# A change to a kernel

A Trainium2 kernel in raw Bass. Each change is traced through the code before it is run; then its result is given, and at the end why.

## The inputs

From the reference program:

~~~python
D_MODEL = 1024
BATCH = 1
SEQ = 1024
DEPTH = 2
GLA_HEADS = 4
GLA_DK = 32
GLA_DV = 64
GLA_RANK = 16
GLA_GATE_TEMP = 16.0
DIFF_HEADS = 4
DIFF_HD = 64
DIFF_DV = 2 * DIFF_HD
HGRN_HEADS = 4
HGRN_DK = 64
HGRN_DV = 64
CHUNK = 16
Q_BLOCK = 128
ROPE_THETA = 10000.0
EPS = 1e-6
F_FLOOR = 1e-30
GLA_W = GLA_HEADS * GLA_DV
DIFF_W = DIFF_HEADS * DIFF_DV
HGRN_W = HGRN_HEADS * HGRN_DV
MIX_W = GLA_W + DIFF_W + HGRN_W
IN_SIZES = (
    GLA_HEADS * GLA_DK, GLA_HEADS * GLA_DK, GLA_W, GLA_W, GLA_RANK, GLA_RANK,
    DIFF_HEADS * 2 * DIFF_HD, DIFF_HEADS * 2 * DIFF_HD, DIFF_W, DIFF_W,
    HGRN_HEADS * HGRN_DK, HGRN_HEADS * HGRN_DK, HGRN_HEADS * HGRN_DK, HGRN_W, HGRN_W,
)
IN_W = sum(IN_SIZES)
DEPTH_2 = 1
CHUNK_2 = 64
PLE_DIM = 256
D_MIX = D_MODEL
D_CONV = D_MIX // 2
D_LRU = D_MIX - D_CONV
CONV_HEADS = 8
LRU_HEADS = 8
LRU_HEAD_DIM = D_LRU // LRU_HEADS
CONV_WIDTH = 31
LRU_CONV_WIDTH = 4
LRU_C = 8.0
N_GROUPS = 4
EXPERTS_PER_GROUP = 8
TOP_K = 2
def setup_inputs(seed=0):
    out = dict(first_inputs(seed))
    for name, value in second_inputs(seed + 1).items():
        if name != "x":
            out[name + "_2"] = value
    return out
def setup_inputs(seed=0):
    import zlib
    import numpy as np
    out = dict(_drawn_inputs(seed))
    spreads = {}
    factors = {'conv_dw_b_2': 3.787,
     'conv_ln_g_2': 3.069,
     'conv_ln_b_2': 5.168,
     'lru_b_r_2': 46.23,
     'lru_b_i_2': 29.845,
     'b_group_2': 5.073,
     'b_expert_2': 5.536,
     'g_ple_2': 8.0,
     'g_ple_proj_2': 3.886}
    for name, (base, spread) in spreads.items():
        noise = np.random.default_rng([zlib.crc32(name.encode()), seed]).standard_normal(out[name].shape)
        drawn = base * np.exp(spread * noise) if base else spread * noise
        out[name] = __import__('jax').numpy.asarray(drawn.astype(out[name].dtype))
    for name, factor in factors.items():
        out[name] = (out[name] * factor).astype(out[name].dtype)
    return out
~~~

## The kernel

This version passes the check below. Parts that the changes do not touch are left out, as marked.

~~~python
from contextlib import ExitStack
import math
import numpy as np
import concourse.bass as bass
from concourse import mybir
F32 = mybir.dt.float32
I32 = mybir.dt.int32
U32 = mybir.dt.uint32
ALU = mybir.AluOpType
ACT = mybir.ActivationFunctionType
AX = mybir.AxisListType
P = 128
# ... lines 13 to 47 left out
    def wait(self, n=None):
# ... lines 49 to 209 left out
        for part in (*between[u], *at_end[u], *after_out[u], after_norm[u]):
# ... lines 211 to 306 left out
        def project(b, part=None):
# ... lines 308 to 1216 left out
                        dve.wait_ge(s_post, 16)
                    nc.vector.scalar_tensor_tensor(z[:, t % 2, :], z[:, t % 2, :], rstd[:, t:t + 1], post[:],
                                                   ALU.mult, ALU.mult).then_inc(s_z1, 1)
                    dve.wait_ge(s_z1, t + 1)
                    dve.wait_ge(s_x[t % 2], 16 * (t // 2 + 1))
                    nc.vector.tensor_tensor(z[:, t % 2, :], z[:, t % 2, :], xt[:, t % 2, :], ALU.add).then_inc(s_z2, 1)
            if front:
                for t in range(2, TT):
                    front.turned(dve, t)
                    if t + 2 < TT:
                        dve.wait_ge(s_nr, t + 3)
                        front.norm(dve, t + 2)
                front.lambdas(dve, junk)
def bass_stack(nc, d, roots):
    x_all = nc.dram_tensor("x_layers", [DEPTH + 1, SEQ, D], F32, kind="Internal").ap()
    y_dram = nc.dram_tensor("mixed", [KT, P, SEQ], F32, kind="Internal").ap()
    with ExitStack() as ctx:
        sb = lambda name, shape, dt=F32: ctx.enter_context(nc.sbuf_tensor(name, shape, dt))
        K = sb("consts", [P, K_N])
        s_k = ctx.enter_context(nc.semaphore("consts_in"))
        all_cols = sb("cols", [P, DEPTH, C_N])
        all_rows = sb("rows", [P, DEPTH, S_N])
        s_id = ctx.enter_context(nc.semaphore("identity_in"))
        def first_params(sp):
            sp.dma_start(K[:, K_NH:K_N], d["consts"][:, K_NH:K_N]).then_inc(s_id, 16)
            sp.dma_start(K[:, 0:K_H], d["consts"][:, 0:K_H]).then_inc(s_id, 16)
            sp.dma_start(all_cols[:], d["cols"].rearrange("o p n -> p o n")).then_inc(s_id, 16)
        def more_params(sp):
            for l in range(DEPTH):
                sp.dma_start(all_rows[:, l, :], d["rows"][l:l + 1, R_LQ:R_N].broadcast_to([P, S_N])).then_inc(s_k, 16)
            sp.dma_start(K[:, K_H:K_NH], d["consts"][:, K_H:K_NH]).then_inc(s_k, 16)
        def w_in(l, off, width):
            return d["w_in"][l, :, off:off + width].rearrange("(k p) n -> p k n", p=P)
        sides = [sb(f"side{l}", [P, KT, SEQ]) for l in range(2)]
        smalls = [sb(f"small{l}", [P, 16]) for l in range(DEPTH)]
        vt, gt = sb("da_v", [P, TT, 512]), sb("da_g", [P, TT, 512])
        qk01 = sb("da_qk01", [P, 2, 2, SEQ])
        wt = sb("gs_w", [P, SCAN_RING, KT, P])
        x_in = d["x"].rearrange("b s d -> (b s) d")
        x_of = lambda n: (lambda t: (x_all[n] if n else x_in)[t * P:(t + 1) * P, :])
        tags = ["uv"[l] + "_" for l in range(DEPTH)]
        sems = [[] for l in range(DEPTH)]
        def semaphore(l, name):
            sems[l].append(nc.alloc_semaphore(name=tags[l] + name))
            return sems[l][-1]
        s_w = [[semaphore(l, f"gs_w{i}") for i in range(SCAN_RING)] for l in range(DEPTH)]
        def first_loads(l):
            def load(sp):
                for i, (name, off, w) in enumerate(SCAN_LOADS[:SCAN_RING]):
                    sp.dma_start(wt[:, i, :, 0:w], w_in(l, off, w)).then_inc(s_w[l][i], 16)
            return load
        for l in range(DEPTH):
            tag = tags[l]
            S = lambda name, l=l: semaphore(l, name)
            hT, other = sides[l % 2], sides[1 - l % 2]
            def front_of(n):
                cols, rows = all_cols[:, n], all_rows[:, n]
                return lambda *at: NextFront(nc, S, tags[n], sides[n % 2], cols[:, C_PRE:C_PRE + 8], K, w_in(n, DV, 512),
                                             rows, cols, vt, smalls[n], first_loads(n), roots[:, n - 1], x_of(n), *at)
            with ExitStack() as sctx:
                cols, rows = all_cols[:, l], all_rows[:, l]
                if l == 0:
                    layer_front(nc, S, tag, x_of(l), cols[:, C_PRE:C_PRE + 8], hT, K, w_in(l, DV, 512), rows, cols, vt, smalls[l],
                                first_loads(l), (first_params, more_params, s_id, s_k), None)
                scans = gated_scans(nc, S, sctx, tag, l, w_in, lambda l: d["wa2"][l], wt, s_w[l], hT, other,
                                    vt, gt, qk01, y_dram, K, cols)
                layer_attend(nc, S, sctx, tag, scans, lambda j: w_in(l, (DQ, DK)[j] + 256, 256),
                             d["w_out"][l].rearrange("(k p) n -> p k n", p=P), x_of(l), x_of(l + 1),
                             hT, vt, gt, qk01, smalls[l], y_dram, d["rows"][l:l + 1, R_POST:R_POST + D].broadcast_to([P, D]), K, roots[:, l],
                             front_of(l + 1) if l + 1 < DEPTH else None)
            nc.all_engine_barrier()
            nc.clear_and_free_semaphores(sems[l])
            nc.all_engine_barrier()
        return x_all
D_CONV = 512
CT = D_CONV // P
CONV_W, LRU_W, LRU_C = 31, 4, 8.0
N_GROUPS, PER_GROUP = 4, 8
N_EXP = N_GROUPS * PER_GROUP
D_EXP = 512
# ... lines 1297 to 1304 stand in the diff
N_SLOTS = (N_PASS + N_OVER) * P
BIG = 1e30
(C2_MIX, C2_CW, C2_CB, C2_LG, C2_LB, C2_LW, C2_LCB, C2_BR, C2_BI, C2_LAM, C2_PLE, C2_N) = (
    0, 8, 132, 136, 140, 144, 160, 164, 168, 172, 176, 184)
ARENA = 20 * 2048
A_Y = CT * (CONV_W - 1 + SEQ) + CT * (LRU_W - 1 + SEQ)
A_X = A_Y + 2 * CT * SEQ
R2_FFN, R2_B, R2_PLE, R2_PROJ, R2_FIN, R2_N = 0, 1024, 1060, 2084, 3108, 4132
(K2_ONE, K2_MEAN, K2_TRI, K2_REV, K2_REVG, K2_E, K2_O, K2_TOK, K2_EPS, K2_REVC, K2_EC, K2_BASE, K2_CAP, K2_ERM, K2_I, K2_THR, K2_N) = (
    0, 128, 256, 384, 416, 420, 452, 468, 476, 477, 478, 479, 607, 735, 863, 991, 991 + N_SLOTS // P + 1)
def mixer(nc, S, arena, x_tile, w_dram, wr_dram, w_out_dram, hT, K, K2, cols, params, roots, zero, clear_extra):
    column = dict(v=0, g=D_CONV, x=2 * D_CONV, l=3 * D_CONV)
    order = [(n, column[n[0]] + P * int(n[1]))
             for n in "g0 v0 g1 v1 g2 v2 g3 v3 x0 x1 x2 x3 l0 l1 l2 l3".split()]
    items = [n for n, _ in order]
    tiles = list(range(CT))
    halves = lambda *names: [(n, f) for n in names for f in range(2)]
    gates = [("w", j, w, f) for j in tiles for w in range(2) for f in range(2)]
    uses = ([("g0", 0), ("v0", 0), ("g0", 1), ("v0", 1)] + halves(*items[2:12]) + [("mean", f) for f in range(2)] + halves("l0") + [("var", f) for f in range(2)]
            + gates + halves("l1", "l2", "l3"))
    use_no = {b: n for n, b in enumerate(uses)}
    POOL_TILE = 1
    PAD = CONV_W - 1
    with ExitStack() as ctx:
        sb = lambda name, shape, dt=F32: ctx.enter_context(nc.sbuf_tensor(name, shape, dt))
        taken = [0]
        def take(*shape):
            n = math.prod(shape)
            flat = arena[:, taken[0]:taken[0] + n]
            taken[0] += n
            if len(shape) == 1:
                return flat
            if len(shape) == 2:
                return flat.rearrange("p (a b) -> p a b", b=shape[1])
            return flat.rearrange("p (a b c) -> p a b c", b=shape[1], c=shape[2])
        ub = take(CT, PAD + SEQ)
        xb = take(CT, LRU_W - 1 + SEQ)
        cb, gl = take(CT, SEQ), take(CT, SEQ)
        wt = take(4, KT * P).rearrange("p a (k n) -> p a k n", n=P)
        wri = take(2, CT, P)
        sg = take(2, HALF)
        scratch = take(4, SEQ)
        th, prod = scratch, scratch[:, 0:3]
        xr = take(CT, SEQ)
        sd = take(SEQ)
        ria = take(2 * CT, SEQ)
        ra, ia = ria[:, 0:CT], ria[:, CT:2 * CT]
        xt, xn = ria, xr
        w_out = arena[:, 0:KT * D]
        sp_ = sb("mx_sp", [P, 6, CT])
        pp = [ctx.enter_context(nc.psum_tensor(f"mx_p{i}", [P, HALF], F32)) for i in range(4)]
        pc = ctx.enter_context(nc.psum_tensor("mx_pc", [P, 2, SEQ], F32))
        p_t = pc.rearrange("p a (k n) -> p a k n", n=P)
        s_w = [S(f"mx_w{i}") for i in range(4)]
        s_x = [S(f"mx_x{t}") for t in range(TT)]
        (s_kb, s_cols, s_k2, s_zero, xn_dve, xn_act, x_turned, h_ready) = (
            S("mx_" + n) for n in ("kb", "co", "k2", "ze", "xd", "xa", "xt", "hr"))
        s_wri, s_clear, s_c, s_pc = S("mx_wri"), S("mx_clear"), S("mx_chain"), S("mx_pool")
        proj_done = Signal(S("mx_proj"), [b for b in uses if b[0] in items])
        act_read = Signal(S("mx_ar"), [b for b in uses if b[0] in items and b[0][0] != "v"])
        u_ready = Signal(S("mx_ur"), [b for b in uses if b[0][0] == "v" and b[0] in items])
        conv_done = Signal(S("mx_cv"), [j for j in tiles if j != POOL_TILE])
        s_pconv, s_prod = S("mx_pv"), S("mx_prod")
        c_ready = Signal(S("mx_cr"), [0, 2, 1, 3])
        s_mu, s_cen, s_sq, s_var, s_sd, s_nrm = (S("mx_mu"), S("mx_cen"), S("mx_sq"), S("mx_var"), S("mx_sd"), S("mx_nrm"))
        y_conv, y_lru, s_wo = S("mx_yc"), S("mx_yl"), S("mx_wo")
        lconv, xr_ready = Signal(S("mx_lc"), tiles), Signal(S("mx_xr"), tiles)
        gate_sum, gate_read = Signal(S("mx_gs"), gates), Signal(S("mx_gr"), gates)
        s_sp, s_nl, s_th, s_a, s_rt, s_ix = S("mx_sp"), S("mx_nl"), S("mx_th"), S("mx_a"), S("mx_rt"), S("mx_ix")
        half = lambda ap, f: ap[:, f * HALF:(f + 1) * HALF]
        bank = lambda b: pp[use_no[b] % 4]
        conv_col = lambda tap, j: cols[:, C2_CW + tap * CT + j:C2_CW + tap * CT + j + 1]
        conv_out = {0: pc[:, 0], 2: pc[:, 1], 3: pc[:, 0]}
        short_out = lambda j: pc[:, (j + 1) % 2]
        ident = K[:, 0:P]
        def normed(pe, t):
            pe.wait_ge((xn_dve, xn_act)[t % 2], t // 2 + 1)
        def bank_free(pe, b):
            n = use_no[b] - 4
            if n < 0:
# ... lines 1385 to 1722 left out
def project_route(nc, S, ctx, first_half, second_half, embed_space, y_of, w_out, in_row, banks, x_tile, x3_dram, hf_dram, wr_dram, p_dram, w_ple, em_dram,
# ... lines 1724 to 1774 left out
    NB, NK = N_SLOTS // P, 2 * TT
    past, in_block, which, at = take(NK, NB + 1), take(NK, NB), G("which", NK), G("at", NK)
# ... lines 1777 to 1787 left out
        for to, at in ((gain, R2_FFN), (bias, R2_B)):
# ... lines 1789 to 1941 left out
    def vector(dve):
# ... lines 1943 to 2013 left out
        c.link(V.tensor_scalar(nb[:], nb[:], float(N_PASS), float(P), ALU.add, ALU.mult))
# ... lines 2015 to 2050 left out
def expert_passes():
    units = [(n, r) for n, r in enumerate(RANK_ORDER) for _ in range(RANK_UNITS[r])]
    passes = []
    for b in range(N_PASS):
# ... lines 2055 to 2082 left out
def experts(nc, S, arena, w1, w3, w2, hf_dram, y_slots, R, idx, K, K2, y_of, w_out, ahead, routing):
# ... lines 2084 to 2091 left out
    with ExitStack() as ctx:
# ... lines 2093 to 2109 left out
        s_g, s_o = [S("ex_g0"), S("ex_g1")], [S("ex_o0"), S("ex_o1")]
# ... lines 2111 to 2121 left out
        with nc.Block() as block:
            @block.sync
            def _(sp):
# ... lines 2125 to 2127 left out
                for i, (n, j, p) in enumerate(loads):
                    if n not in ids:
                        r = RANK_ORDER[n]
# ... lines 2131 to 2154 left out
            def _(pool):
# ... lines 2156 to 2165 left out
                for b in range(2, N_PASS):
                    gather(b)
            @block.tensor
            def _(pe):
                def arrived(n, j, p):
                    i = at[n, j, p]
                    pe.wait_ge(s_ring[i % NR], 16 * (i // NR + 1))
                def turn_x(b):
                    pe.wait_ge(s_g[b % 2], 16 * (b // 2 + 1))
                    if b:
                        pe.wait_ge(x_read, b)
                    for k in range(KT):
                        last = nc.tensor.transpose(p_x[:, k, :], xe[:, b % 2, k * P:(k + 1) * P], ident)
                    last.then_inc(x_turned, 1)
                def first(b):
                    pe.wait_ge(x_read, b + 1)
                    if b:
                        pe.wait_ge(h_mul, b)
                    for j, ps in enumerate((p_1, p_3)):
                        for k in range(KT):
                            if k % 4 == 0:
                                for n in sorted({n for n, _, _ in passes[b]}):
                                    arrived(n, j, k // 4)
                            for n, c, width in passes[b]:
                                last = nc.tensor.matmul(ps[c:c + width, :], xT[:, b % 2, k, c:c + width], w13(n, j, k),
                                                        start=(k == 0), stop=(k == KT - 1))
                            if k % 4 == 3:
                                last.then_inc(h_part, 1)
                def turn_h(b):
                    pe.wait_ge(h_mul, b + 1)
                    if b:
                        pe.wait_ge(h_read, b)
                    for k in range(FT):
                        last = nc.tensor.transpose(p_t[:, k, :], hid[:, k * P:(k + 1) * P], ident)
                    last.then_inc(h_turned, 1)
                def second(b):
                    pe.wait_ge(h_read, b + 1)
                    if b:
                        pe.wait_ge(y_read, b)
                    for k in range(FT):
                        if k % 2 == 0:
                            for n in sorted({n for n, _, _ in passes[b]}):
                                arrived(n, 2, k // 2)
                        for f in range(2):
                            for n, c, width in passes[b]:
                                last = nc.tensor.matmul(p_y[c:c + width, f * HALF:(f + 1) * HALF], hidT[:, b % 2, k, c:c + width],
                                                        w2_(n, k, f), start=(k == 0), stop=(k == FT - 1))
                        if k % 2:
                            last.then_inc(y_part, 1)
                route.tensor(pe)
                turn_x(0)
                for b in range(N_PASS):
                    first(b)
                    if b + 1 < N_PASS:
                        turn_x(b + 1)
                    if b:
                        second(b - 1)
                    else:
                        route.embedded(pe)
                    turn_h(b)
                second(N_PASS - 1)
            @block.scalar
            def _(act):
                def copy_x(b):
                    act.wait_ge(x_turned, b + 1)
                    if b >= 2:
                        act.wait_ge(h_part, 4 * (b - 1))
                    nc.scalar.activation(xT[:, b % 2], p_x[:], ACT.Copy).then_inc(x_read, 1)
                route.scalar(act, lambda act: copy_x(0))
                for b in range(N_PASS):
                    act.wait_ge(h_part, 4 * (b + 1))
                    if b:
                        act.wait_ge(h_mul, b)
                    nc.scalar.activation(sil[:], p_1[:], ACT.Silu).then_inc(h_act, 1)
                    if b + 1 < N_PASS:
                        copy_x(b + 1)
                    act.wait_ge(h_turned, b + 1)
                    if b >= 2:
                        act.wait_ge(y_part, 2 * (b - 1))
                    nc.scalar.activation(hidT[:, b % 2], p_t, ACT.Copy).then_inc(h_read, 1)
                    if b:
                        act.wait_ge(y_read, b)
                        act.dma_start(y_slots(b - 1), ye[:, (b - 1) % 2]).then_inc(s_o[(b - 1) % 2], 16)
                act.wait_ge(y_read, N_PASS)
                act.dma_start(y_slots(N_PASS - 1), ye[:, (N_PASS - 1) % 2]).then_inc(s_o[(N_PASS - 1) % 2], 16)
                for j in range(2):
                    act.wait_ge(s_o[j], 16 * N_PASS // 2)
            @block.vector
            def _(dve):
                route.vector(dve)
                for b in range(N_PASS):
                    dve.wait_ge(h_act, b + 1)
                    if b:
                        dve.wait_ge(h_turned, b)
                    nc.vector.tensor_tensor(hid[:].rearrange("p (k c) -> p k c", k=FT), by_part(p_3[:], FT), by_part(sil[:], FT),
                                            ALU.mult).then_inc(h_mul, 1)
                    if b:
                        dve.wait_ge(y_part, 2 * b)
                        if b >= 3:
                            dve.wait_ge(s_o[(b - 1) % 2], 16 * ((b - 1) // 2))
                        nc.vector.tensor_copy(ye[:, (b - 1) % 2], p_y[:]).then_inc(y_read, 1)
                dve.wait_ge(y_part, 2 * N_PASS)
                dve.wait_ge(s_o[(N_PASS - 1) % 2], 16 * ((N_PASS - 1) // 2))
                nc.vector.tensor_copy(ye[:, (N_PASS - 1) % 2], p_y[:]).then_inc(y_read, 1)
def extra_blocks(nc, S, arena, sems, w1, w3, w2, hf_dram, y_slots, idx, K, over):
    with ExitStack() as ctx:
        sb = lambda name, shape, dt=F32: ctx.enter_context(nc.sbuf_tensor(name, shape, dt))
        taken = [0]
        def take(n, inner=None):
            flat = arena[:, taken[0]:taken[0] + n]
            taken[0] += n
            return flat.rearrange("p (k n) -> p k n", n=inner) if inner else flat
        wa = [take(KT * D_EXP, D_EXP) for _ in range(2)]
        wb = take(FT * D, D)
        xe = take(D)
        xT = take(KT * P, P)
        sil, hid = take(D_EXP), take(D_EXP)
        hidT = take(FT * P, P)
        ye = take(D)
        col = sb("xb_i", [P, 1], I32)
        p_x = ctx.enter_context(nc.psum_tensor("xb_px", [P, KT, P], F32))
        p_1 = ctx.enter_context(nc.psum_tensor("xb_p1", [P, D_EXP], F32))
        p_3 = ctx.enter_context(nc.psum_tensor("xb_p3", [P, D_EXP], F32))
        p_t = ctx.enter_context(nc.psum_tensor("xb_pt", [P, FT, P], F32))
        p_y = ctx.enter_context(nc.psum_tensor("xb_py", [P, D], F32))
        first_sem = len(sems)
        s_w = [S("xb_w1"), S("xb_w3"), S("xb_w2")]
        s_i, s_t, s_r, s_h, s_a, s_m, s_y, s_e, s_o = (S("xb_i"), S("xb_t"), S("xb_r"), S("xb_h"),
                                                            S("xb_a"), S("xb_m"), S("xb_y"), S("xb_e"), S("xb_o"))
        s_g = ctx.enter_context(nc.semaphore("xb_gathered"))
        ident = K[:, K_ID:K_ID + P]
        n_over = nc.values_load(over[0:1, 0:1], min_val=0, max_val=N_OVER)
        with nc.If(n_over > 0):
            with nc.Fori(0, N_OVER) as o:
                with nc.If(n_over > o):
                    with nc.Block() as block:
                        @block.sync
                        def _(sp):
                            e = sp.value_load(over[0:1, bass.ds(o + 1, 1)], min_val=0, max_val=N_EXP - 1)
                            for n, w in enumerate((w1, w3)):
                                sp.dma_start(wa[n].rearrange("p k n -> p (k n)"), w(e)).then_inc(s_w[n], 16)
                            sp.dma_start(wb[:].rearrange("p k n -> p (k n)"), w2(e)).then_inc(s_w[2], 16)
                            sp.wait_ge(s_e, 1)
                            sp.dma_start(y_slots(o + N_PASS), ye[:]).then_inc(s_o, 16)
                            sp.wait_ge(s_o, 16)
                        @block.gpsimd
                        def _(pool):
                            pool.wait_ge(s_i, 1)
                            nc.gpsimd.indirect_dma_start(xe[:], None, hf_dram,
                                                         bass.IndirectOffsetOnAxis(ap=col[:], axis=0)).then_inc(s_g, 16)
                        @block.tensor
                        def _(pe):
                            pe.wait_ge(s_g, 16 * o + 16)
                            for k in range(KT):
                                last = nc.tensor.transpose(p_x[:, k, :], xe[:, k * P:(k + 1) * P], ident)
                            last.then_inc(s_t, 1)
                            pe.wait_ge(s_r, 1)
                            for n, ps in enumerate((p_1, p_3)):
                                pe.wait_ge(s_w[n], 16)
                                for k in range(KT):
                                    last = nc.tensor.matmul(ps[:], xT[:, k, :], wa[n][:, k, :], start=(k == 0), stop=(k == KT - 1))
                            last.then_inc(s_h, 1)
                            pe.wait_ge(s_m, 1)
                            for k in range(FT):
                                last = nc.tensor.transpose(p_t[:, k, :], hid[:, k * P:(k + 1) * P], ident)
                            last.then_inc(s_t, 1)
                            pe.wait_ge(s_r, 2)
                            pe.wait_ge(s_w[2], 16)
                            for k in range(FT):
                                for f in range(2):
# ... lines 2336 to 2347 left out
                        def _(dve):
                            nc.vector.tensor_copy(col[:], idx[:, bass.ds(o + N_PASS, 1)]).then_inc(s_i, 1)
# ... lines 2350 to 2358 left out
def finish(nc, S, arena, ahead, x_dram, em_dram, y_dram, out_dram, rows_dram, ple_gain, R, K):
    NB = 4
    with ExitStack() as ctx:
# ... lines 2362 to 2386 left out
        s_x, s_o = ahead.s_x + [S(f"fn_x{i}") for i in range(2, NB)], two("o")
        s_y = [ctx.enter_context(nc.semaphore(f"fn_y{i}")) for i in range(NB)]
# ... lines 2389 to 2394 left out
        with nc.Block() as block:
# ... lines 2396 to 2462 left out
            def _(act):
# ... lines 2464 to 2483 left out
                for t in range(TT):
# ... lines 2485 to 2498 left out
                    act.dma_start(out_dram[t * P:(t + 1) * P, :], fo[:, t % 2]).then_inc(s_o[t % 2], 16)
# ... lines 2500 to 2513 left out
                for f in range(2):
                    act.wait_ge(s_f, t + 1 + f)
                    act.dma_start(half(out_dram[t * P:(t + 1) * P, :], f), half(fo[:, t % 2], f)).then_inc((s_o[t % 2], s_last)[f], 16)
                for j in range(2):
                    act.wait_ge(s_o[j], 16 * TT // 2)
                act.wait_ge(s_last, 16)
            @block.vector
            def _(dve):
# ... lines 2522 to 2532 left out
                for t in range(TT):
# ... lines 2534 to 2548 left out
                    if t >= 2:
                        dve.wait_ge(s_o[t % 2], 16 * (t // 2))
# ... lines 2551 to 2562 left out
                dve.wait_ge(s_o[t % 2], 16 * (t // 2))
# ... lines 2564 to 2566 left out
def second_block(nc, d, x_dram, roots, out):
# ... lines 2568 to 2572 left out
    with ExitStack() as ctx:
# ... lines 2574 to 2588 left out
        def clear_extra(sp, sem):
            sp.dma_start(slot_rows[N_PASS:].rearrange("b p n -> p b n"),
# ... lines 2591 to 2639 left out
def constants2():
# ... lines 2641 to 2656 left out
    for r in range(N_EXP):
        c[r, K2_BASE:K2_BASE + P] = RANK_FIRST[r] * UNIT
        c[r, K2_CAP:K2_CAP + P] = RANK_UNITS[r] * UNIT
# ... lines 2660 to 2706 left out
~~~

## The check

Each version is built for the chip and then run in the instruction-level simulator with its race detector on. The run must end, and the outputs must be finite and agree with the reference within bounds. A version can fail by a data race, a semaphore race, a deadlock, NaN or inf, wrong values, a read of memory that it has not written, or a refusal by the build. The simulator fills memory that was never written with NaN and refuses most reads of bytes that still belong to an earlier tile. The race detector takes semaphore waits and drains, with what follows from them, as order. Queue order serves between TensorE's matmuls and transposes, except in the row-tile case below; on another engine it does not order a compute instruction's write after an earlier compute instruction's read, whatever the distance. It also counts as data races, when nothing orders them, two engines on one PSUM bank and 32-partition quadrant, reads included; two matmuls from different row tiles of one tiling mode into one bank and quadrant; and two Pool instructions in which different Q7 cores both read or both write the same 16 partitions, the cores being counted from each operand's start partition. A wait on an engine's compute instruction covers its earlier compute instructions. Most reads of SBUF or PSUM bytes last written under another tensor's name are refused, padding included.

## Change 1, to the kernel above

~~~diff
--- before.py
+++ after.py
@@ -1297,8 +1297,8 @@
 FT = D_EXP // P
 PLE = 256
 UNIT = 32
-RANK_ORDER = (7, 31, 16, 11, 18, 14, 0, 26, 29, 9, 2, 23, 21, 4, 10, 3, 28, 24, 6, 8, 13, 12, 15, 5, 22, 30, 27, 17, 1, 19, 25, 20)
-RANK_UNITS = (8, 6, 5, 5, 4, 4, 4, 4) + (3,) * 9 + (2,) * 14 + (1,)
+RANK_ORDER = (7, 28, 8, 4, 16, 17, 0, 29, 9, 18, 19, 1, 20, 30, 10, 5, 21, 22, 2, 12, 31, 11, 6, 23, 24, 3, 13, 25, 26, 14, 15, 27)
+RANK_UNITS = (8, 6, 5, 5, 4, 4, 4, 4) + (3,) * 8 + (2,) * 12 + (1,) * 4
 RANK_FIRST = {r: sum(RANK_UNITS[q] for q in RANK_ORDER[:n]) for n, r in enumerate(RANK_ORDER)}
 N_PASS = sum(RANK_UNITS) * UNIT // P
 N_OVER = 2 * SEQ // P
~~~

### Trace

1. The single hunk alters RANK_ORDER (a new permutation) and RANK_UNITS (a new unit count per rank). Derived from them are RANK_FIRST, N_PASS, N_SLOTS, NB, K2_N, the constants K2_BASE and K2_CAP, the packing in `expert_passes`, and every loop and semaphore count in `experts` that uses N_PASS, among them s_g, s_o, h_part, h_mul, h_read, y_part, y_read. No buffer, bank or semaphore is added.

2. Lengths. Old RANK_UNITS: 8+9+14+1 = 32 entries, and new: 8+8+12+4 = 32. New RANK_ORDER holds 7,28,8,4,16,17,0,29,9,18,19,1,20,30,10,5,21,22,2,12,31,11,6,23,24,3,13,25,26,14,15,27, which is each of 0..31 once. RANK_FIRST is therefore defined for every rank.

3. Sums. The first eight are 8+6+5+5+4·4 = 40. Old total: 40+27+28+1 = 96 units, so N_PASS = 96·32/128 = 24. New total: 40+24+24+4 = 92 units, so N_PASS = 92·32/128 = 23, exact. N_PASS goes from even to odd. N_OVER stays 2048/128 = 16, N_SLOTS becomes 39·128, and NB becomes 39.

4. Does the packing put a matmul output at an odd place? New units are 4 for rank 7, then 1+3 (28, 8), 4, 2+2 (16, 17), 8, 1+3, 2+2, 6+2, 1+3, 4, 2+2, 5+3, 1+3, 4, 2+2, 5+3, 2+2, then 3+3+2. A group with 1 then 3 gives starts 0 and 32. The old order had this too: 7 fills a pass, then 31 (1 unit) and 16 (3 units). The last eight units split as 3+1 and 2+2, a start at 96 for the piece of rank 15 and 0 for its remainder, then 64 for rank 27. The body of `expert_passes` is left out, so how it cuts wide pieces stays open; all starts are multiples of 32.

5. Are the sizes still consistent? K2_N is `991 + N_SLOTS // P + 1` = 1031, and takes of NB columns shrink by one, so space only falls. RANK_FIRST·UNIT and RANK_UNITS·UNIT fill K2_BASE and K2_CAP from the same tables. Overflow slots begin at N_PASS in `y_slots(o + N_PASS)` and `idx[:, bass.ds(o + N_PASS, 1)]`, with o up to 15, so index 38 of 39. In range.

6. Double-buffer parity in `experts`. The scalar engine issues `act.dma_start(y_slots(b - 1), ye[:, (b - 1) % 2]).then_inc(s_o[(b - 1) % 2], 16)` for b = 1..22, that is passes 0..21, and after the loop pass 22 on `s_o[(N_PASS - 1) % 2]` = s_o[0]. Even passes 0,2,..,22 number 12, giving s_o[0] = 192. Odd passes 1,3,..,21 number 11, giving s_o[1] = 176.

7. Vector waits on these. At b = 3: s_o[0] ≥ 16·1, met by pass 0. At b = 12: s_o[1] ≥ 16·5 = 80, passes 1,3,5,7,9 give 80. At b = 22: s_o[1] ≥ 16·10 = 160, passes 1..19 odd give 160. After the loop: s_o[0] ≥ 16·11 = 176, even passes 0..20 give 176. All are met, so the last copy of p_y and the last store do go out.

8. The closing waits: `for j in range(2): act.wait_ge(s_o[j], 16 * N_PASS // 2)`. Python evaluates 16·23 = 368, then // 2 = 184. For j = 0: 192 ≥ 184 holds once all twelve stores finish. For j = 1: 176 ≥ 184 never holds, since eleven stores of 16 are all that the printed code issues on s_o[1]. With N_PASS = 24 the wait was 192 and twelve stores on each side met it exactly, so no further increment was needed there. The scalar engine halts at this wait for ever.

9. Is the wait also too weak for j = 0? 184 lies between 176 and 192, so it would pass with the last store only partly complete; the Trainium skill's "DMA: Bandwidth & Descriptors" says that only the full count means all data landed. That fault sits just before the j = 1 wait, but anything that would use the store comes after a block that never ends.

10. The other counts: final `dve.wait_ge(y_part, 2 * N_PASS)` = 46 against 2 increments per pass over 23 passes = 46; y_read ≥ 23 against 22 in the loop plus 1; h_part ≥ 4·23 = 92 against 92. These meet.

11. Weighing: the unmet wait on s_o[1] is certain on every schedule and stops the scalar engine at the end of `experts`, before extra blocks and `finish` can run. The weak wait on s_o[0] comes behind it, and left-out lines could only matter by refusing the build or racing earlier, for which nothing printed speaks. The forecast is a hang: s_o[1] would stay at 176 against 184.

Verdict before the run: it deadlocks (chance of passing: 3 in 100).

### Result

The version failed with a semaphore race.

~~~text
SemaphoreRace: Activation (I-17543) waits for semaphore $133 ex_o0 >= 184, which can be met part-way through Activation (I-17541) (incremented it to 192): on hardware the wait may pass before all of it has landed.
~~~

## Trying a fix

Steps 8 and 9 found it. The message's ex_o0 is `s_o[0]`; 184 is `16 * N_PASS // 2`, and 192 is the value after Activation's last store. The closing wait must count each parity's stores: 192 for `s_o[0]`, 176 for `s_o[1]`.

~~~diff
--- before.py
+++ after.py
@@ -2250,5 +2250,5 @@
                 act.dma_start(y_slots(N_PASS - 1), ye[:, (N_PASS - 1) % 2]).then_inc(s_o[(N_PASS - 1) % 2], 16)
                 for j in range(2):
-                    act.wait_ge(s_o[j], 16 * N_PASS // 2)
+                    act.wait_ge(s_o[j], 16 * ((N_PASS + 1 - j) // 2))
             @block.vector
             def _(dve):
~~~

With `N_PASS` at 23 the new waits are 16·12 = 192 and 16·11 = 176, exactly what the twelve even and eleven odd stores supply, so neither passes part-way nor hangs. No buffer or semaphore is added. The printed waits in the loops already count by parity. What remains open is the left-out ring loading and packing, where an odd pass count or the cut rank 15 could hide a second fault; that seems unlikely. Chance of passing: 87 in 100.

The patched version passed the check.

The pass confirms both closing thresholds, 192 and 176, in the simulator; the version was not run on a chip. The patch cures the fault: each wait now takes exactly its own stores. It gives up no overlap and keeps the new rank tables whole. The try named the ring loading and the packing as open, being left out; this run found no fault there. `16 * TT // 2` in `finish` keeps the old form, which suits an even count of tiles.

## Why change 1 failed

Unless an earlier wait has already counted the increments in full, a wait on a DMA semaphore may pass only at a count that whole DMAs make up. The Trainium skill's "DMA: Bandwidth & Descriptors" gives the ground: a DMA's 16 arrives in parts, and only the full count means that all data landed. An even `N_PASS` kept the halved total exact. On a chip (not run) the j = 0 wait is truly too weak, and the j = 1 wait would by the arithmetic never end.

The trace in hindsight. Step 9 held the reported fault: it said the j = 0 wait "would pass with the last store only partly complete". It then set this aside because the block never ends, and step 11 said the weak wait "comes behind" the hang. Step 9 itself says the opposite, that it "sits just before the j = 1 wait".

`for j in range(2)` runs j = 0 first, on the same engine. A semaphore race, by the message's own wording, is here a wait that can be met part-way through an increment. It needs no later reader of the stored data, so nothing has to come after the block for it to count. Ranking by the order in which the waits are met would have given a semaphore race.

Step 8's arithmetic for j = 1 is right, but the run stopped before that wait was reported.

To carry over. When a change alters a pass count, recount the increments on each DMA semaphore against every closing wait; with two alternating semaphores an odd count makes them differ. A threshold that falls part-way through a DMA's increment is itself a semaphore race, unless an earlier wait has already counted that increment in full, and it ranks ahead of a hang at a later wait on the same engine.
